# A change to a kernel

A Trainium2 kernel in Tile. Each change is traced through the code before it is run; then its result is given, and at the end why.

## The inputs

From the reference program:

~~~python
D_MODEL = 1024
BATCH = 1
SEQ = 2048
DEPTH = 2
CHUNK = 64
PLE_DIM = 256
N_A = DEPTH // 2
N_B = DEPTH - N_A
POOL_WINDOWS = (2, 4, 8, 16)
N_POOL_GROUPS = len(POOL_WINDOWS)
POOL_GROUP_DIM = D_MODEL // N_POOL_GROUPS
POOL_WMAX = max(POOL_WINDOWS)
SB_HEADS = 16
SB_HEAD_DIM = D_MODEL // SB_HEADS
SB_SCALE = SB_HEAD_DIM ** -0.5
Q_BLOCK = 128
EPS = 1e-6
kernel_name = "yoco_pool_stickbreaking_hybrid"
_drawn_inputs = setup_inputs
def setup_inputs(seed: int = 0) -> dict:
    key = jax.random.key(seed)
    ks = jax.random.split(key, 20)
    D, C = D_MODEL, POOL_GROUP_DIM
    f32 = jnp.float32
    def nrm(k, shape, fan_in, gain=1.0):
        return jax.random.normal(k, shape, f32) * (gain * fan_in ** -0.5)
    def gain(k, shape):
        return 1.0 + 0.05 * jax.random.normal(k, shape, f32)
    return {
        "x": jax.random.normal(ks[0], (BATCH, SEQ, D), f32),
        "p": jax.random.normal(ks[1], (DEPTH, BATCH, SEQ, PLE_DIM), f32),
        "a_norm": gain(ks[2], (N_A, D)),
        "a_w_in": nrm(ks[3], (N_A, D, 2 * D), D),
        "a_w_group": nrm(ks[4], (N_A, N_POOL_GROUPS, C, C), C),
        "a_scale": gain(ks[5], (N_A, D)),
        "a_w_out": nrm(ks[6], (N_A, D, D), D, 0.5),
        "kv_norm": gain(ks[7], (D,)),
        "w_kv": nrm(ks[8], (D, 2 * D), D),
        "k_norm": gain(ks[9], (SB_HEAD_DIM,)),
        "b_norm": gain(ks[10], (N_B, D)),
        "b_w_in": nrm(ks[11], (N_B, D, 2 * D), D),
        "b_q_norm": gain(ks[12], (N_B, SB_HEAD_DIM)),
        "b_w_out": nrm(ks[13], (N_B, D, D), D, 0.5),
        "ple_w": nrm(ks[14], (DEPTH, PLE_DIM, D), PLE_DIM, 0.5),
        "ple_gate_w": nrm(ks[15], (DEPTH, D, D), D),
    }
def setup_inputs(seed=0):
    import zlib
    import numpy as np
    out = dict(_drawn_inputs(seed))
    spreads = {}
    factors = {'a_norm': 3.169,
     'a_scale': 4.426,
     'kv_norm': 6.002,
     'k_norm': 8.0,
     'b_norm': 5.954,
     'b_q_norm': 8.0}
    for name, (base, spread) in spreads.items():
        noise = np.random.default_rng([zlib.crc32(name.encode()), seed]).standard_normal(out[name].shape)
        drawn = base * np.exp(spread * noise) if base else spread * noise
        out[name] = __import__('jax').numpy.asarray(drawn.astype(out[name].dtype))
    for name, factor in factors.items():
        out[name] = (out[name] * factor).astype(out[name].dtype)
    return out
~~~

## The kernel

This version passes the check below.

~~~python
import heapq
from collections import deque
from contextlib import ExitStack
import concourse.bass as bass
import concourse.tile as tile
from concourse import mybir
from concourse._compat import with_exitstack
from concourse.masks import make_identity
F32 = mybir.dt.float32
F32R = mybir.dt.float32r
AF = mybir.ActivationFunctionType
ALU = mybir.AluOpType
AX = mybir.AxisListType
P = 128
D = 1024
S = 2048
KT = D // P
NH = 16
HD = 64
W5 = 512
WB = 256
NSUB = S // W5
EPS = 1e-6
WIN = (2, 4, 8, 16)
HALO = 16
UNITS = 9
LAG_T, LAG_G = 3, 4
def f(ap):
    return ap.bitcast(F32)
@with_exitstack
def trunk_kernel(ctx, tc, x, p, a_norm, wu_t, wz_a, w_group, a_scale, a_w_out, kv_norm, w_kv,
                 k_norm, b_norm, b_w_q, b_w_z, b_q_norm, b_w_out, ple_a, ple_b, gate_a, gate_b, out):
    nc = tc.nc
    V, A, G = nc.vector, nc.scalar, nc.gpsimd
    state = {"solo": True, "boot": True, "hold": False, "turn": 0, "lo": 0, "since": 0, "until": 0, "next": 0}
    class T:
        @staticmethod
        def matmul(*a, **k):
            return held_in_order(nc.tensor.matmul(*a, **k))
        @staticmethod
        def transpose(*a, **k):
            return held_in_order(nc.tensor.transpose(*a, **k))
    def held_in_order(ins):
        return tc.keep_in_program_order(ins) if state["hold"] else ins
    waiting = []
    time = {"now": 0, "seq": 0}
    def after(n, do):
        heapq.heappush(waiting, (time["now"] + n, time["seq"], do))
        time["seq"] += 1
    def store(n, **k):
        after(n, lambda: nc.sync.dma_start(**k))
    def late(n, *todo):
        def do():
            for op in todo:
                tc.keep_in_program_order(op())
        after(n, do)
    def pass_time(n=1):
        time["now"] += n
        while waiting and waiting[0][0] <= time["now"]:
            heapq.heappop(waiting)[2]()
    def timed(gen):
        for _ in gen:
            pass_time()
            yield
    cp = ctx.enter_context(tc.tile_pool(name="cp", bufs=1))
    dram = ctx.enter_context(tc.tile_pool(name="dram", bufs=1, space=bass.MemoryType.DRAM))
    ident = cp.tile([P, P], F32, name="ident")
    make_identity(nc, ident)
    ones = cp.tile([P, 1], F32, name="ones")
    V.memset(ones, 1.0)
    floor = cp.tile([P, W5], F32, name="floor")
    V.memset(floor, 0.0)
    G.affine_select(out=floor[:, W5 - P :], in_=floor[:, W5 - P :], pattern=[[-1, P]], compare_op=ALU.is_gt,
                    fill=1.0, base=0, channel_multiplier=1)
    neghalf = cp.tile([P, 8], F32, name="neghalf")
    V.memset(neghalf, -0.5)
    rcnt = cp.tile([P, 4, HALO], F32, name="rcnt")
    for g, w in enumerate(WIN):
        V.memset(rcnt[:, g, :], 1.0 / w)
        for i in range(w - 1):
            V.memset(rcnt[:, g, i : i + 1], 1.0 / (i + 1))
    g_a = cp.tile([P, KT], F32, name="g_a")
    gains = cp.tile([P, 3 * KT], F32, name="gains")
    g_s, g_b, g_kv = (gains[:, i * KT : (i + 1) * KT] for i in range(3))
    gqk = cp.tile([P, 1], F32, name="gqk")
    gs = cp.tile([P, 2], F32, name="gs")
    halo = [[cp.tile([P, HALO], F32, name=f"halo{o}_{i}") for i in range(2)] for o in range(KT)]
    for o in range(KT):
        V.memset(halo[o][0], 0.0)
    def scratch(name, shape):
        return dram.tile(shape, F32, name=name)
    x2d = [[scratch(f"x2d{s}_{o}", [P, W5]) for o in range(KT)] for s in range(NSUB)]
    zd = [[scratch(f"zd{s}_{o}", [P, W5]) for o in range(KT)] for s in range(NSUB)]
    od = [[scratch(f"od{s}_{o}", [P, 2, W5]) for o in range(KT)] for s in range(NSUB)]
    qd = [[scratch(f"qd{s}_{h}", [2, HD, W5]) for h in range(NH)] for s in range(NSUB)]
    kd = [[scratch(f"kd{s}_{h}", [2, HD, W5]) for h in range(NH)] for s in range(NSUB)]
    vd = [[scratch(f"vd{s}_{b}", [8, P, 4, P]) for b in range(2)] for s in range(NSUB)]
    vraw = [scratch(f"vraw{b}", [S, W5]) for b in range(2)]
    pool = ctx.enter_context(tc.tile_pool(name="pool", bufs=2))
    psum = ctx.enter_context(tc.tile_pool(name="psum", bufs=2, space=bass.MemoryType.PSUM))
    def flat(tag, bufs, dt=F32):
        return lambda nm, dt=dt: pool.tile([P, W5], dt, tag=tag, name=nm, bufs=bufs)
    io = flat("io", 4)
    tmp_ = lambda nm: pool.tile([P, HALO + W5], F32, tag="tmp", name=nm, bufs=6)
    tmp = lambda nm: tmp_(nm)[:, 0:W5]
    row = flat("row", 6)
    keyt = flat("kk", 2, F32R)
    valt = flat("vv", 2, F32R)
    qryt = flat("q", 4, F32R)
    ppt = flat("pp", 8)
    pair = lambda nm: pool.tile([P, 2, W5], F32R, tag="act", name=nm, bufs=16)
    t4 = lambda nm: pool.tile([P, 2, W5], F32R, tag="t4", name=nm, bufs=4)
    att = lambda nm: pool.tile([P, 2, W5], F32R, tag="at", name=nm, bufs=3)
    def bank(tag, nm):
        return psum.tile([P, W5], F32, tag=tag, name=nm)
    def dense():
        if not state["solo"]:
            return bank("psd", "psd")
        state["turn"] += 1
        return bank(("psd", "psl", "pso")[state["turn"] % 3], "psd")
    def turned():
        return bank("psa", "pst").rearrange("q (j t) -> q j t", j=4)
    def rsqrt_mean(out_ap, ss, n, tag):
        w = ss.shape[-1]
        ms = pool.tile([P, w], F32, tag=tag + "ms", name="ms")
        G.tensor_scalar(out=ms, in0=ss, scalar1=1.0 / n, scalar2=EPS, op0=ALU.mult, op1=ALU.add)
        G.tensor_tensor(out=out_ap, in0=ms, in1=neghalf[:, 0:w], op=ALU.pow)
    def booted(ins):
        if state["boot"]:
            tc.keep_in_program_order(ins)
    def split(pr, src, lo, n=0):
        high = lambda: A.copy(out=pr[:, 0], in_=src)
        low = lambda: lo.tensor_tensor(out=pr[:, 1], in0=src, in1=f(pr[:, 0]), op=ALU.subtract)
        if n and not state["solo"]:
            late(n, high, low)
        else:
            high()
            low()
    once = {}
    plan = []
    later = []
    wq = {"out": 0, "back": 0, "cap": 1}
    held = deque()
    def put_split(pr, raw, kts, gain):
        if gain is None:
            A.copy(out=pr[:, 0], in_=raw)
            state["lo"] += 1
            (G if state["lo"] % 3 and not state["boot"] else V).tensor_tensor(out=pr[:, 1], in0=raw, in1=f(pr[:, 0]), op=ALU.subtract)
            return
        for i, kt in enumerate(kts):
            g = gain[:, kt : kt + 1]
            booted(A.activation(out=pr[:, 0, i], in_=raw[:, i], func=AF.Identity, scale=g))
            booted(V.scalar_tensor_tensor(out=pr[:, 1, i], in0=raw[:, i], scalar=g, in1=f(pr[:, 0, i]),
                                          op0=ALU.mult, op1=ALU.subtract))
    def unit(key, src, kts, n, gain, keep):
        kk = len(kts)
        pr = pool.tile([P, 2, kk, n], F32R, tag="wpair", name="wpair", bufs=UNITS)
        if key in once:
            nc.sync.dma_start(out=f(pr), in_=once[key])
            return pr, kts
        raw = io("wraw").rearrange("q (k n) -> q k n", k=kk)
        booted(nc.sync.dma_start(out=raw, in_=src[:, kts[0] : kts[-1] + 1]))
        def finish():
            put_split(pr, raw, kts, gain)
            if keep:
                store(70, out=once[key], in_=f(pr))
        if keep:
            once[key] = scratch(f"once{len(once)}", [P, 2, kk, n])
        if state["boot"]:
            later.append(finish)
        else:
            finish()
        return pr, kts
    def pump():
        while wq["out"] < len(plan) and wq["out"] - wq["back"] < wq["cap"]:
            key, src, kts, n, gain, keep = plan[wq["out"]]
            if src is None and (key not in once or wq["out"] < first_chunk):
                return
            held.append(unit(key, src, kts, n, gain, keep))
            wq["out"] += 1
    def take(n):
        pump()
        return [held.popleft() for _ in range(n)]
    def give_back():
        wq["back"] += 1
        pump()
    PAIRS = [(0, 1), (2, 3), (4, 5), (6, 7)]
    def plan_block(nm, src, b, gain=None, keep=False, order=PAIRS):
        for kts in order:
            plan.append(((nm, b, kts), None if src is None else src[b], kts, WB, gain, keep))
    def plan_wide(nm, src, b, gain, keep):
        for kt in range(KT):
            plan.append(((nm, b, kt), src[b], (kt,), W5, gain, keep))
    def plan_kvq(s, b):
        keep = s >= b
        plan_wide("q", b_w_q, b, g_b, keep)
        plan_wide("k", w_kv, b, g_kv, keep)
        plan_wide("v", w_kv, 2 + b, g_kv, keep)
    def plan_group(g):
        plan.append((("wg", g), w_group[g], (0, 1), WB, None, False))
    def plan_post():
        for b in range(4):
            plan_block("bo", b_w_out, b)
        for b in range(4):
            plan_block("bg", gate_b, b)
            plan_block("bl", ple_b, b, order=PAIRS[:1])
    for s in range(NSUB):
        for g in (3, 2, 1, 0):
            if s == 0:
                plan_group(g)
            plan_block("za", wz_a, g, g_a, True)
            plan_block("wf", None, g)
        for b in range(4):
            plan_block("ao", a_w_out, b, keep=True, order=PAIRS[::-1])
        for b in range(4):
            plan_block("ag", gate_a, b, keep=True)
            plan_block("al", ple_a, b, keep=True, order=PAIRS[:1])
        if s:
            plan_kvq(s, 0)
        for b in range(4):
            plan_block("zb", b_w_z, b, g_b, True)
        if not s:
            plan_kvq(s, 0)
        plan_kvq(s, 1)
        if s == 0:
            first_chunk = len(plan)
    for c in range(NSUB):
        plan_post()
    def product(ps, us, acts, c0, back):
        n = len(acts)
        i = 0
        for u, kts in us:
            for e, kt in enumerate(kts):
                hi, lo = (u[:, l, e, c0 : c0 + P] for l in range(2))
                T.matmul(ps, hi, acts[kt][:, 0], start=(i == 0), stop=False)
                yield
                T.matmul(ps, hi, acts[kt][:, 1], start=False, stop=False)
                yield
                i += 1
                T.matmul(ps, lo, acts[kt][:, 0], start=False, stop=(i == n))
                if back and e == len(kts) - 1:
                    give_back()
                yield
    def product2(pss, us, acts):
        n = sum(len(kts) for _, kts in us)
        i = [0, 0]
        for part, back in ((us[:-1], False), (us[-1:], True)):
            for k in range(2):
                for u, kts in part:
                    for e, kt in enumerate(kts):
                        hi, lo = (u[:, l, e, k * P : k * P + P] for l in range(2))
                        T.matmul(pss[k], hi, acts[kt][:, 0], start=(i[k] == 0), stop=False)
                        yield
                        T.matmul(pss[k], hi, acts[kt][:, 1], start=False, stop=False)
                        yield
                        i[k] += 1
                        T.matmul(pss[k], lo, acts[kt][:, 0], start=False, stop=(i[k] == n))
                        yield
        for _ in us:
            give_back()
    maps = {}
    def fold_load(g):
        raws = {}
        for h in range(2):
            for c in range(2):
                raws[c, h] = io("uraw")
                nc.sync.dma_start(out=raws[c, h], in_=wu_t[2 * g + c, :, h * W5 : (h + 1) * W5])
        fold_split(g, raws)
    def fold_split(g, raws):
        parts = maps[g] = {}
        for h in range(2):
            for c in range(2):
                hi, lo = ppt("uh", F32R), ppt("ul", F32R)
                booted(A.copy(out=hi, in_=raws[c, h]))
                booted(V.tensor_tensor(out=lo, in0=raws[c, h], in1=f(hi), op=ALU.subtract))
                parts[c, h] = (hi, lo)
    def fold(g):
        parts = maps.pop(g)
        (wg, _), = take(1)
        for kts in PAIRS:
            ps = dense().rearrange("q (e n) -> q e n", e=2)
            for e, kt in enumerate(kts):
                ks = slice(kt % 4 * P, kt % 4 * P + P)
                for c in range(2):
                    for l, r in ((0, 0), (1, 0), (0, 1)):
                        T.matmul(ps[:, e], parts[c, kt // 4][l][:, ks], wg[:, r, c],
                                 start=(c == 0 and l == r), stop=(c == 1 and r == 1))
                        yield
            pr = pool.tile([P, 2, 2, WB], F32R, tag="wpair", name="wpair", bufs=UNITS)
            for e, kt in enumerate(kts):
                gn = g_a[:, kt : kt + 1]
                booted(A.activation(out=pr[:, 0, e], in_=ps[:, e], func=AF.Identity, scale=gn))
                booted(V.scalar_tensor_tensor(out=pr[:, 1, e], in0=ps[:, e], scalar=gn, in1=f(pr[:, 0, e]),
                                              op0=ALU.mult, op1=ALU.subtract))
            assert plan[wq["out"]][0] == ("wf", g, kts) and wq["out"] - wq["back"] < UNITS
            held.append((pr, kts))
            wq["out"] += 1
            d = once["wf", g, kts] = scratch(f"wf{g}_{kts[0]}", [P, 2, 2, WB])
            store(60, out=d, in_=f(pr))
        give_back()
    def bcast(r, nm):
        ps = turned()
        for j in range(4):
            T.transpose(ps[:, j, :], r[:, j : j + 1].to_broadcast([P, P]), ident)
        rb = pool.tile([P, W5], F32, tag="rb", name="rb" + nm, bufs=2)
        A.copy(out=rb, in_=ps.rearrange("q j t -> q (j t)"))
        return rb
    def token_norm(total, nm):
        ps = turned()
        for j in range(4):
            T.matmul(ps[:, 0, j : j + 1], total[:, j * P : (j + 1) * P], ones, start=True, stop=True)
        return rooted(ps, nm)
    def rooted(ps, nm):
        ss = pool.tile([P, 4], F32, tag="ss" + nm, name="ss")
        A.copy(out=ss, in_=ps[:, 0, 0:4])
        r = pool.tile([P, 4], F32, tag="r" + nm, name="r")
        rsqrt_mean(r, ss, D, nm)
        return r
    def gather_squares(ck, nm, o, src):
        if o == 0:
            ck[nm] = pool.tile([P, W5], F32, tag="acc", name="acc", bufs=1)
            A.activation(out=ck[nm], in_=src, func=AF.Square)
            return
        sq = tmp("sq")
        A.activation(out=sq, in_=src, func=AF.Square)
        G.tensor_tensor(out=ck[nm], in0=ck[nm], in1=sq, op=ALU.add)
    chunk = [{} for _ in range(NSUB)]
    first_x, first_u = [], {}
    def load_first():
        two = [t4("u0") for _ in range(2)]
        for h in range(2):
            for c in range(2):
                first_u[c, h] = f(two[h])[:, c]
                ins = (nc.scalar if c else nc.sync).dma_start(out=first_u[c, h],
                                                             in_=wu_t[6 + c, :, h * W5 : (h + 1) * W5])
                if not c:
                    booted(ins)
            if h == 0:
                pump()
        nc.scalar.dma_start(out=g_a, in_=a_norm)
        for o in range(KT):
            xin = (qryt, ppt, keyt, valt)[(0, 2, 0, 3, 0, 2, 0, 3)[o]]("xin", F32)
            ins = (nc.scalar if o == 1 else nc.sync).dma_start(out=xin, in_=x[o * P : (o + 1) * P, 0:W5])
            if o != 1:
                booted(ins)
            first_x.append(xin)
            if o in (3, 5, 7):
                wq["cap"] += 1
                pump()
        wq["cap"] = UNITS
        pump()
    def cast_first(os):
        for o in os:
            pr = pair("xp")
            booted(A.copy(out=pr[:, 0], in_=first_x[o]))
            booted(V.tensor_tensor(out=pr[:, 1], in0=first_x[o], in1=f(pr[:, 0]), op=ALU.subtract))
            chunk[0].setdefault("x", []).append(pr)
    def square_first(i):
        if i == 0:
            chunk[0]["sums"] = turned()
        sq = tmp("sq")
        booted(A.activation(out=sq, in_=first_x[i], func=AF.Square))
        for j in range(4):
            T.matmul(chunk[0]["sums"][:, 0, j : j + 1], sq[:, j * P : (j + 1) * P], ones,
                     start=(i + j == 0), stop=(i == KT - 1 and j == 3))
    def root_first():
        chunk[0]["r1"] = rooted(chunk[0].pop("sums"), "x")
    def norm_first():
        chunk[0]["rb1"] = bcast(chunk[0].pop("r1"), "x")
    def warm():
        ps = bank("pso", "warm")
        for _ in range(3):
            T.matmul(ps, ident, floor, start=True, stop=True)
    def boot():
        state["hold"] = True
        load_first()
        warm()
        later.pop(0)()
        fold_split(3, first_u)
        run = fold(3)
        def folds(n):
            for _ in range(n):
                next(run, None)
        cast_first(range(4))
        folds(13)
        later.pop(0)()
        cast_first((4, 5))
        later.pop(0)()
        cast_first((6, 7))
        later.pop(0)()
        later.pop(0)()
        folds(36)
        for dst, v in ((g_s, a_scale), (g_b, b_norm), (g_kv, kv_norm), (gs[:, 0:1], k_norm), (gs[:, 1:2], b_q_norm)):
            nc.sync.dma_start(out=dst, in_=v)
        booted(V.scalar_tensor_tensor(out=gqk, in0=gs[:, 1:2], scalar=HD ** -0.5, in1=gs[:, 0:1],
                                      op0=ALU.mult, op1=ALU.mult))
    def prep(s):
        ck = chunk[s]
        ck["x"] = []
        for o in range(KT):
            xin = io("xin")
            nc.sync.dma_start(out=xin, in_=x[o * P : (o + 1) * P, s * W5 : (s + 1) * W5])
            pr = pair("xp")
            split(pr, xin, G)
            ck["x"].append(pr)
            gather_squares(ck, "acc1", o, xin)
            yield
        r = token_norm(ck["acc1"], "x")
        yield
        ck["rb1"] = bcast(r, "x")
        yield
    def silu(ps, rb):
        zr, sg = tmp("zr"), tmp("sg")
        V.tensor_tensor(out=zr, in0=ps, in1=rb, op=ALU.mult)
        A.activation(out=sg, in_=zr, func=AF.Sigmoid)
        G.tensor_tensor(out=zr, in0=zr, in1=sg, op=ALU.mult)
        return zr
    def pooled(s, o, ps, zr):
        ck, g = chunk[s], o // 2
        win = WIN[g]
        ub, us = tmp_("ub"), tmp_("us")
        G.tensor_copy(out=ub[:, 0:HALO], in_=halo[o][s % 2])
        V.tensor_tensor(out=ub[:, HALO:], in0=ps, in1=ck["rb1"], op=ALU.mult)
        G.tensor_copy(out=halo[o][(s + 1) % 2], in_=ub[:, W5 : W5 + HALO])
        cur, lo, sh = ub, 0, 1
        while sh < win:
            lo += sh
            n = HALO + W5 - sh
            V.tensor_tensor(out=us[:, lo:][:, ::-1], in0=cur[:, lo:][:, ::-1], in1=cur[:, lo - sh : n][:, ::-1],
                            op=ALU.add)
            cur, sh = us, sh * 2
        if s == 0:
            t0 = pool.tile([P, HALO], F32, tag="t0", name="t0")
            V.tensor_tensor(out=t0, in0=us[:, HALO : 2 * HALO], in1=rcnt[:, g], op=ALU.mult)
        po = us[:, HALO:]
        V.scalar_tensor_tensor(out=po, in0=po, scalar=1.0 / win, in1=ub[:, HALO:], op0=ALU.mult, op1=ALU.subtract)
        if s == 0:
            V.tensor_tensor(out=po[:, 0:HALO], in0=t0, in1=ub[:, HALO : 2 * HALO], op=ALU.subtract)
        V.scalar_tensor_tensor(out=po, in0=po, scalar=g_s[:, o : o + 1], in1=zr, op0=ALU.mult, op1=ALU.mult)
        pr = pair("mp")
        split(pr, po, G if o > 1 else V, 10)
        ck["m"][o] = pr
    def hooked(gen, hooks):
        for n, _ in enumerate(gen):
            for h in hooks.get(n, ()):
                h()
            yield
    def mixer_first():
        ck = chunk[0]
        ck["m"] = {}
        us = take(4)
        pss = [dense(), dense()]
        yield from product(pss[0], us, ck["x"], 0, 0)
        hooks = {15 + 3 * i: [lambda i=i: square_first(i)] for i in range(3)}
        yield from hooked(product(pss[1], us, ck["x"], P, 1), hooks)
        us = take(4)
        zs = []
        hooks = {3 * i: [lambda i=i: square_first(3 + i)] for i in range(5)}
        hooks[12] += [root_first] + later
        later.clear()
        hooks |= {21: [norm_first], 22: [lambda: zs.extend(silu(ps, ck["rb1"]) for ps in pss)]}
        for k in range(2):
            ps = dense()
            yield from hooked(product(ps, us, ck["x"], k * P, k), {} if k else hooks)
            pooled(0, 6 + k, ps, zs[k])
        state["boot"] = state["hold"] = False
        fold_load(2)
        while later:
            later.pop(0)()
    def mixer(s):
        ck = chunk[s]
        if s == 0:
            yield from mixer_first()
        else:
            ck["m"] = {}
        for g in (3, 2, 1, 0)[s == 0 :]:
            if s == 0:
                yield from fold(g)
            us, zs = take(4), []
            for k in range(2):
                ps = dense()
                yield from product(ps, us, ck["x"], k * P, k)
                zs.append(silu(ps, ck["rb1"]))
            if s == 0 and g:
                fold_load(g - 1)
            us = take(4)
            for k in range(2):
                ps = dense()
                yield from product(ps, us, ck["x"], k * P, k)
                pooled(s, 2 * g + k, ps, zs[k])
    def out_steps(acts, residual):
        res, ahead = [], deque()
        def request(o):
            if o < KT:
                xr = io("xr")
                nc.sync.dma_start(out=xr, in_=residual(o))
                ahead.append(xr)
        request(0)
        request(1)
        for b in range(4):
            us = take(4)
            pss = [dense(), dense()] if b == 0 else []
            if pss:
                yield from product2(pss, us, acts)
            for k in range(2):
                if pss:
                    ps = pss[k]
                else:
                    ps = dense()
                    yield from product(ps, us, acts, k * P, k)
                xr = ahead.popleft()
                request(2 * b + k + 2)
                V.tensor_tensor(out=xr, in0=ps, in1=xr, op=ALU.add)
                pr = pair("x1")
                split(pr, xr, V if k else G, 7)
                res.append(pr)
        return res
    def load_ple(l, c):
        ple = []
        for k in range(2):
            pin = io("pin")
            nc.sync.dma_start(out=pin, in_=p[l, k * P : (k + 1) * P, c * W5 : (c + 1) * W5])
            pr = pair("ple")
            split(pr, pin, V)
            ple.append(pr)
        return ple
    def gate_steps(x1, ple, put, ahead=lambda: None):
        for b in range(4):
            us, ul = take(4), take(1)
            if b == 1:
                ahead()
            pss = [dense(), dense()] if b == 0 else []
            if pss:
                yield from product2(pss, us, x1)
            for k in range(2):
                o = 2 * b + k
                xj = tmp("xj")
                G.tensor_tensor(out=xj, in0=f(x1[o][:, 0]), in1=f(x1[o][:, 1]), op=ALU.add)
                if pss:
                    ps = pss[k]
                else:
                    ps = dense()
                    yield from product(ps, us, x1, k * P, k)
                sg = tmp("sg")
                A.activation(out=sg, in_=ps, func=AF.Sigmoid)
                pl = dense()
                yield from product(pl, ul, ple, k * P, k)
                V.tensor_tensor(out=sg, in0=pl, in1=sg, op=ALU.mult)
                V.tensor_tensor(out=sg, in0=sg, in1=xj, op=ALU.add)
                put(o, sg)
    lag = []
    STEPS = []
    for j in (0, 2):
        STEPS += [(j, kt) for kt in range(4)]
        STEPS += [(j + i, kt + 4 * (1 - i)) for kt in range(4) for i in (1, 0)]
        STEPS += [(j + 1, kt) for kt in range(4, KT)]
    def kvq(s, kind, b):
        ck = chunk[s]
        us = take(KT)
        banks, early = {}, []
        for j, kt in STEPS:
            tk = slice(j * P, (j + 1) * P)
            if kt == 0:
                banks[j] = dense()
            u = us[kt][0]
            for xh, wh in ((0, 0), (1, 0), (0, 1)):
                T.matmul(banks[j], ck["x2"][kt][:, xh, tk], u[:, wh, 0], start=(kt == 0 and xh == wh),
                         stop=(kt == KT - 1 and wh == 1))
                if j == 3 and wh:
                    give_back()
                yield
            calm = state["solo"] or 7 <= state["since"] <= state["until"] - 3
            if lag and calm and time["now"] >= max(state["next"], lag[0][0]):
                lag.pop(0)[1]()
                state["next"] = time["now"] + 9
            if kt < KT - 1:
                continue
            done = [(j, banks.pop(j))]
            if "r2" not in ck:
                qs = row("qs")
                A.copy(out=qs, in_=done[0][1])
                early.append((j, qs))
                if j == 0:
                    continue
                ck["r2"] = token_norm(ck["acc2"], "y")
                done = early
            if kind == "v" and j == 3:
                while lag:
                    lag.pop(0)[1]()
            for i, ps in done:
                rj = ck["r2"][:, i : i + 1]
                (valued if kind == "v" else keyed)(s, kind, b, i, ps, rj)
    def valued(s, kind, b, j, ps, rj):
        vr = row("vr")
        A.activation(out=vr, in_=ps, func=AF.Identity, scale=rj)
        vs = tmp("vs")
        r0 = s * W5 + j * P
        store(6, out=vraw[b][r0 : r0 + P], in_=vr)
        def shifted():
            if r0:
                nc.sync.dma_start(out=vs, in_=vraw[b][r0 - 1 : r0 + P - 1])
                return
            V.memset(vs[0:1], 0.0)
            for lo, hi in ((0, 112), (112, P - 1)):
                nc.sync.dma_start(out=vs[lo + 1 : hi + 1], in_=vraw[b][lo:hi])
        after(16, shifted)
        after(38, lambda: differences(s, b, j, vr, vs))
    def differences(s, b, j, vr, vs):
        G.tensor_tensor(out=vs, in0=vs, in1=vr, op=ALU.subtract)
        vs = vs.rearrange("q (h d) -> q h d", d=HD)
        vv = t4("vv").rearrange("q l (h d) -> q (l h d)", d=HD).rearrange("q (h l d) -> q h l d", l=2, d=HD)
        late(10, lambda: A.copy(out=vv[:, :, 0, :], in_=vs),
             lambda: V.tensor_tensor(out=vv[:, :, 1, :], in0=vs, in1=f(vv[:, :, 0, :]), op=ALU.subtract))
        store(22, out=vd[s][b][:, :, j, :].rearrange("h q n -> q h n"),
              in_=f(vv).rearrange("q h e d -> q h (e d)"))
    def keyed(s, kind, b, j, ps, rj):
        qs = row("qs")
        q8 = qs.rearrange("q (h d) -> q h d", d=HD)
        A.activation(out=qs, in_=ps, func=AF.Identity, scale=rj)
        sq = tmp("sqq")
        A.activation(out=sq, in_=qs, func=AF.Square)
        ss = pool.tile([P, 8], F32, tag="ssq", name="ssq")
        rq = pool.tile([P, 8], F32, tag="rq", name="rq")
        V.tensor_reduce(out=ss, in_=sq.rearrange("q (h d) -> q h d", d=HD), op=ALU.add, axis=AX.X)
        rsqrt_mean(rq, ss, HD, "q")
        V.tensor_tensor(out=q8, in0=q8, in1=rq.unsqueeze(2).to_broadcast([P, 8, HD]), op=ALU.mult)
        rows = chunk[s].setdefault((kind, b), [])
        rows.append(qs)
        if j < 3:
            return
        def finish(m):
            pt = turned()
            for i in range(4):
                T.transpose(pt[:, i, :], rows[i][:, m * P : (m + 1) * P], ident)
            pt = pt.rearrange("q j t -> q (j t)")
            hl = t4("hl")
            A.activation(out=f(hl[:, 1]), in_=pt, func=AF.Identity, scale=1.0 if kind == "k" else gqk)
            A.copy(out=hl[:, 0], in_=f(hl[:, 1]))
            G.tensor_tensor(out=hl[:, 1], in0=f(hl[:, 1]), in1=f(hl[:, 0]), op=ALU.subtract)
            for e in range(2):
                store(18, out=(kd if kind == "k" else qd)[s][8 * b + 2 * m + e].rearrange("l d n -> d l n"),
                      in_=f(hl)[e * HD : (e + 1) * HD])
        for m in range(4):
            lag.append((time["now"] + 34, lambda m=m: finish(m)))
    def every(gen, n, side):
        i = 0
        for _ in gen:
            i += 1
            if i % n == 0:
                next(side, None)
            yield
    def put_x2(s):
        ck = chunk[s]
        ck["x2"] = []
        def put(o, t):
            store(12, out=x2d[s][o], in_=t)
            pr = pair("x2")
            split(pr, t, V, 5)
            ck["x2"].append(pr)
            gather_squares(ck, "acc2", o, t)
        return put
    def gate_z(s):
        ck = chunk[s]
        def put(o, zr):
            sg = tmp("sg")
            A.activation(out=sg, in_=zr, func=AF.Sigmoid)
            G.tensor_tensor(out=zr, in0=zr, in1=sg, op=ALU.mult)
            store(20, out=zd[s][o], in_=zr)
        first = []
        if "r2" in ck:
            ck["rb2"] = bcast(ck["r2"], "y")
        else:
            us = take(4)
            pss = [dense(), dense()]
            yield from product2(pss, us, ck["x2"])
            for k in range(2):
                zr = row("zr")
                A.copy(out=zr, in_=pss[k])
                first.append(zr)
            ck["r2"] = token_norm(ck["acc2"], "y")
        for b in range(1 if first else 0, 4):
            us = take(4)
            for k in range(2):
                o = 2 * b + k
                ps = dense()
                for i, _ in enumerate(product(ps, us, ck["x2"], k * P, k)):
                    if first and o == 2 and i == 20:
                        ck["rb2"] = bcast(ck["r2"], "y")
                    if first and o in (2, 3) and i == 21:
                        zr = first[o - 2]
                        V.tensor_tensor(out=zr, in0=zr, in1=ck["rb2"], op=ALU.mult)
                        put(o - 2, zr)
                    yield
                zr = tmp("zr")
                V.tensor_tensor(out=zr, in0=ps, in1=ck["rb2"], op=ALU.mult)
                put(o, zr)
    marks = set()
    def first_part(s):
        ck = chunk[s]
        yield from mixer(s)
        x1 = yield from out_steps(ck["m"], lambda o: x[o * P : (o + 1) * P, s * W5 : (s + 1) * W5])
        ple = load_ple(0, s)
        yield from gate_steps(x1, ple, put_x2(s))
        ck["side"] = prep(s + 1) if s + 1 < NSUB else iter(())
        if not s:
            yield from every(gate_z(s), 48, ck["side"])
        for kind in "qkv":
            yield from every(kvq(s, kind, 0), 48, ck["side"])
        after(60, lambda: marks.add((s, 0)))
        if s:
            yield from every(gate_z(s), 48, ck["side"])
    def second_part(s):
        ck = chunk[s]
        for kind in "qkv":
            if kind == "v" and s + 1 == NSUB:
                load_heads(0, KT)
            yield from every(kvq(s, kind, 1), 96, ck["side"])
        for _ in ck["side"]:
            pass
        after(60, lambda: marks.add((s, 1)))
    heads = {}
    def load_heads(c, n):
        og = heads.setdefault(c, [])
        for h2 in range(len(og), n):
            pr = last.get("pair") if (c, h2) == (NSUB - 1, KT - 1) else None
            if pr is None:
                pr = pair("og")
                nc.sync.dma_start(out=f(pr), in_=od[c][h2])
            og.append(pr)
    def post(c):
        load_heads(c, KT)
        x3 = yield from out_steps(heads[c], lambda o: x2d[c][o])
        ple = load_ple(1, c)
        ahead = (lambda: load_heads(c + 1, 6)) if c + 2 < NSUB else lambda: None
        yield from gate_steps(x3, ple, lambda o, t: store(
            14, out=out[o * P : (o + 1) * P, c * W5 : (c + 1) * W5], in_=t), ahead)
    def stream():
        yield from first_part(0)
        for c in range(NSUB):
            yield from second_part(c)
            if c < NSUB - 1:
                yield from first_part(c + 1)
        for c in range(NSUB - 1):
            yield from post(c)
    kept = []
    def keep(key, src, kts):
        raw = io("kraw").rearrange("q (k n) -> q k n", k=2)
        nc.sync.dma_start(out=raw, in_=src[:, kts[0] : kts[-1] + 1])
        pr = t4("kp").rearrange("q l (k n) -> q l k n", k=2)
        put_split(pr, raw, kts, None)
        d = once[key] = scratch(f"once{len(once)}", [P, 2, 2, WB])
        store(44, out=d, in_=f(pr))
    for b in range(4):
        for kts in PAIRS:
            kept.append((("bo", b, kts), b_w_out[b], kts))
            kept.append((("bg", b, kts), gate_b[b], kts))
        kept.append((("bl", b, PAIRS[0]), ple_b[b], PAIRS[0]))
    def load_q(c, h):
        qa, qb = qryt("qa"), qryt("qb")
        nc.sync.dma_start(out=f(qa), in_=qd[c][h].rearrange("l d n -> (l d) n"))
        left = [0, 1]
        def swap():
            while left:
                l = left.pop()
                tc.keep_in_program_order(A.copy(out=qb[(1 - l) * HD : (2 - l) * HD], in_=qa[l * HD : (l + 1) * HD]))
        return qa, qb, swap
    def load_k(kc, h):
        kk = keyt("kk")
        nc.sync.dma_start(out=f(kk), in_=kd[kc][h].rearrange("l d n -> (l d) n"))
        return kk
    def load_v(kc, h):
        vv = valt("vv").rearrange("q (k n) -> q k n", k=4)
        nc.sync.dma_start(out=f(vv), in_=vd[kc][h // 8][h % 8])
        return vv
    def load_ends(c, b):
        en = pool.tile([P, 4, 4], F32, tag="en", name="en")
        for j in range(4):
            nc.sync.dma_start(out=en[:, :, j], in_=vraw[b][c * W5 + j * P + P - 1].rearrange("(m q) -> q m", q=P))
        return en
    last = {}
    ends = {}
    def front(st, j):
        w = (j + 1) * P if st["diag"] else W5
        r0 = W5 - w
        ps = bank("psl", "psl")
        qs = slice(j * P, (j + 1) * P)
        (qa, qb, swap), kk = st["q"], st["k"]
        swap()
        T.matmul(ps[:, :w], qa[:, qs], kk[:, :w], start=True, stop=False)
        T.matmul(ps[:, :w], qb[:, qs], kk[:, :w], start=False, stop=True)
        pp = ppt("pp")
        A.activation(out=pp[:, r0:], in_=ps[:, :w], func=AF.Sigmoid, scale=-1.0)
        def scan():
            least = floor[:, r0:][:, ::-1] if st["diag"] else floor[:, 0:1].to_broadcast([P, w])
            V.tensor_tensor_scan(out=pp[:, r0:][:, ::-1], data0=pp[:, r0:][:, ::-1], data1=least,
                                 initial=1.0 if st["diag"] else st["carry"][j], op0=ALU.mult, op1=ALU.max)
            st["carry"][j] = pp[:, r0 : r0 + 1]
            st["a"].append((pp, r0))
        return scan
    def turn(st, kt):
        j0 = kt if st["diag"] else 0
        pt = bank("psa", "psa")
        for j in range(j0, 4):
            pp, r0 = st["a"][j]
            T.transpose(pt[:, j * P : (j + 1) * P], pp[:, r0 + kt * P : r0 + (kt + 1) * P], ident)
        at = att("at")
        cs = slice(j0 * P, W5)
        A.copy(out=at[:, 0, cs], in_=pt[:, cs])
        st["at"][kt] = at
        return lambda: V.tensor_tensor(out=at[:, 1, cs], in0=pt[:, cs], in1=f(at[:, 0, cs]), op=ALU.subtract)
    def gather(st, kt):
        cs = slice((kt if st["diag"] else 0) * P, W5)
        if st["diag"] and kt == 0:
            st["o"].append(bank("pso", "pso"))
        if st["last"] and kt == 1 and st["h"] % 2:
            st["zt"] = io("zt")
            nc.sync.dma_start(out=st["zt"], in_=zd[st["c"]][st["h"] // 2])
        po, at, vv = st["o"][0], st["at"].pop(kt), st["v"]
        T.matmul(po[:, cs], vv[:, kt, :], at[:, 0, cs], start=(st["diag"] and kt == 0), stop=False)
        T.matmul(po[:, cs], vv[:, kt, :], at[:, 1, cs], start=False, stop=(st["last"] and kt == 3))
        if st["last"] and kt == 3:
            half, os, c, h2 = st["h"] % 2, st["os"], st["c"], st["h"] // 2
            mine, other = slice(half * HD, (half + 1) * HD), slice((1 - half) * HD, (2 - half) * HD)
            A.copy(out=os[mine], in_=po[other])
            V.tensor_tensor(out=os[mine], in0=po[mine], in1=os[mine], op=ALU.add)
            if half:
                gated(c, h2, os, st["zt"])
    def gated(c, h2, os, zt):
        for j in range(4):
            js = slice(j * P, (j + 1) * P)
            A.activation(out=os[:, js], in_=os[:, js], func=AF.Identity, bias=ends[c, h2 // 4][:, h2 % 4, j : j + 1])
        G.tensor_tensor(out=os, in0=os, in1=zt, op=ALU.mult)
        pr = t4("op")
        split(pr, os, G)
        if (c, h2) == (NSUB - 1, KT - 1):
            last["pair"] = pr
        else:
            store(20, out=od[c][h2], in_=f(pr))
    slots = [(c, h, kc) for c in range(NSUB) for h in range(NH) for kc in range(c, -1, -1)]
    active, head = {}, {}
    run = timed(stream())
    def until(mark):
        while mark not in marks:
            next(run)
    queries = {}
    def begin(i):
        c, h, kc = slots[i]
        until((c, h // 8))
        if kc == c:
            if h % 8 == 0:
                ends[c, h // 8] = load_ends(c, h // 8)
            os = head["os"] if h % 2 else pool.tile([P, W5], F32, tag="os", name="os", bufs=2)
            head.clear()
            head.update(q=queries.pop((c, h), None) or load_q(c, h), carry=[None] * 4, o=[], os=os)
        active[i] = dict(head, c=c, h=h, k=load_k(kc, h), diag=kc == c, last=kc == 0, a=[], at={})
    def begin_v(i):
        c, h, kc = slots[i]
        active[i]["v"] = load_v(kc, h)
    def rate(i):
        c = slots[min(i, len(slots) - 1)][0]
        parts = 66 + (0, 0, -8, -5.5)[c]
        return (parts * 24.0) / (64 * (c + 1) - (5 if c < NSUB - 1 else 0))
    boot()
    until((0, 0))
    state["solo"], state["hold"] = False, True
    begin(0)
    for _ in range(44):
        next(run)
    owed = 0.0
    count = 0
    def fill(share):
        nonlocal owed, count
        owed += share
        state["since"], state["until"] = 0, int(owed)
        while owed >= 1.0:
            state["since"] += 1
            next(run, None)
            owed -= 1.0
            count += 1
            if count % 54 == 0 and kept and (1, 1) in marks:
                keep(*kept.pop(0))
    for n in range(2 * len(slots) + LAG_G + 1):
        i, j = divmod(n, 2)
        i2, j2 = divmod(n - LAG_T, 2)
        i3, j3 = divmod(n - LAG_G, 2)
        both = lambda h: (2 * h, 2 * h + 1)
        if 0 <= i3 < len(slots):
            for kt in both(j3):
                gather(active[i3], kt)
            if j3:
                active.pop(i3)
        lows = [turn(active[i2], kt) for kt in both(j2)] if 0 <= i2 < len(slots) else []
        scans = []
        if i < len(slots):
            if j == 0 and i + 1 < len(slots):
                begin(i + 1)
            elif j == 0:
                load_heads(NSUB - 1, 6)
            scans = [front(active[i], jj) for jj in both(j)]
            st = active[i]
            if st["diag"] and j == 0 and st["h"] % 8 < 7 and st["c"]:
                queries[st["c"], st["h"] + 1] = load_q(st["c"], st["h"] + 1)
            if j and i + 1 < len(slots):
                active[i + 1]["q"][2]()
        if j2 == 1 and -1 <= i2 < len(slots) - 1:
            begin_v(i2 + 1)
        for do in lows + scans:
            do()
        fill(2 * rate(i))
    for _ in run:
        pass
    pass_time(100)
    load_heads(NSUB - 1, KT)
    state["solo"], state["hold"] = True, False
    for _ in timed(post(NSUB - 1)):
        pass
    pass_time(100)
    assert not kept and wq["out"] == len(plan)
_OUTS = [((1024, 2048), 'float32')]
def _laid_out(inputs):
    import numpy as np
    def blocks(w, n):
        k, cols = w.shape
        return w.reshape(k // 128, 128, cols // n, n).transpose(2, 1, 0, 3)
    def column(v):
        return v.reshape(-1, 128).T
    a = {k: np.asarray(v) for k, v in inputs.items()}
    a_in, b_in = a["a_w_in"][0], a["b_w_in"][0]
    group = a["a_w_group"][0]
    return {
        "x": a["x"][0].T,
        "p": a["p"][:, 0].transpose(0, 2, 1),
        "a_norm": column(a["a_norm"][0]),
        "wu_t": a_in[:, :1024].T.reshape(8, 128, 1024),
        "wz_a": blocks(a_in[:, 1024:], 256),
        "a_w_group": np.concatenate([blocks(g, 256) for g in group]),
        "a_scale": column(a["a_scale"][0]),
        "a_w_out": blocks(a["a_w_out"][0], 256),
        "kv_norm": column(a["kv_norm"]),
        "w_kv": blocks(a["w_kv"], 512),
        "k_norm": column(np.tile(a["k_norm"], 2)),
        "b_norm": column(a["b_norm"][0]),
        "b_w_q": blocks(b_in[:, :1024], 512),
        "b_w_z": blocks(b_in[:, 1024:], 256),
        "b_q_norm": column(np.tile(a["b_q_norm"][0], 2)),
        "b_w_out": blocks(a["b_w_out"][0], 256),
        "ple_a": blocks(a["ple_w"][0], 256),
        "ple_b": blocks(a["ple_w"][1], 256),
        "gate_a": blocks(a["ple_gate_w"][0], 256),
        "gate_b": blocks(a["ple_gate_w"][1], 256),
    }
def kernel(**inputs):
    import numpy as _np
    import concourse.bacc as _bacc
    import concourse.tile as _tile
    from concourse import mybir as _mybir
    from concourse.bass_utils import run_bass_kernel_spmd as _run
    nc = _bacc.Bacc("TRN2", target_bir_lowering=False, num_devices=1)
    arrays, args = {}, []
    for name, a in _laid_out(inputs).items():
        a = _np.ascontiguousarray(a)
        arrays[f"in_{name}_dram"] = a
        args.append(nc.dram_tensor(f"in_{name}_dram", a.shape, _mybir.dt.from_np(a.dtype), kind="ExternalInput").ap())
    for i, (shape, dtype) in enumerate(_OUTS):
        dt = _mybir.dt.from_np(_np.dtype(dtype))
        args.append(nc.dram_tensor(f"out_{i}_dram", shape, dt, kind="ExternalOutput").ap())
    with _tile.TileContext(nc, schedule_with_timeline_sim=True) as tc:
        trunk_kernel(tc, *args)
    r = _run(nc, [arrays], core_ids=[0])
    got = tuple(r.results[0][f"out_{i}_dram"] for i in range(len(_OUTS)))
    return _np.ascontiguousarray(got[0].T)[None]
~~~

## The check

Each version is built for the chip and then run in the instruction-level simulator with its race detector on. The run must end, and the outputs must be finite and agree with the reference within bounds. A version can fail by a data race, a semaphore race, a deadlock, NaN or inf, wrong values, a read of memory that it has not written, or a refusal by the build. The simulator fills memory that was never written with NaN and refuses most reads of bytes that still belong to an earlier tile. Tile gives a tile its slot at its first write; tiles of one tag take their slots in the order in which the code first writes them, while other ready work may be reordered; a deadlock over slots is found when the kernel is built.

## Change 1, to the kernel above

~~~diff
--- before.py
+++ after.py
@@ -100,7 +100,13 @@
     psum = ctx.enter_context(tc.tile_pool(name="psum", bufs=2, space=bass.MemoryType.PSUM))
     def flat(tag, bufs, dt=F32):
         return lambda nm, dt=dt: pool.tile([P, W5], dt, tag=tag, name=nm, bufs=bufs)
-    io = flat("io", 4)
+    io_ = flat("io", 4)
+    ring = deque([None] * 4, maxlen=4)
+    def io(nm, owner=None):
+        if ring[0] is not None:
+            settle(ring[0])
+        ring.append(owner)
+        return io_(nm)
     tmp_ = lambda nm: pool.tile([P, HALO + W5], F32, tag="tmp", name=nm, bufs=6)
     tmp = lambda nm: tmp_(nm)[:, 0:W5]
     row = flat("row", 6)
@@ -141,15 +147,16 @@
     later = []
     wq = {"out": 0, "back": 0, "cap": 1}
     held = deque()
+    held_split = tc.keep_in_program_order
     def put_split(pr, raw, kts, gain):
         if gain is None:
-            A.copy(out=pr[:, 0], in_=raw)
+            held_split(A.copy(out=pr[:, 0], in_=raw))
             state["lo"] += 1
             (G if state["lo"] % 3 and not state["boot"] else V).tensor_tensor(out=pr[:, 1], in0=raw, in1=f(pr[:, 0]), op=ALU.subtract)
             return
         for i, kt in enumerate(kts):
             g = gain[:, kt : kt + 1]
-            booted(A.activation(out=pr[:, 0, i], in_=raw[:, i], func=AF.Identity, scale=g))
+            held_split(A.activation(out=pr[:, 0, i], in_=raw[:, i], func=AF.Identity, scale=g))
             booted(V.scalar_tensor_tensor(out=pr[:, 1, i], in0=raw[:, i], scalar=g, in1=f(pr[:, 0, i]),
                                           op0=ALU.mult, op1=ALU.subtract))
     def unit(key, src, kts, n, gain, keep):
@@ -158,7 +165,7 @@
         if key in once:
             nc.sync.dma_start(out=f(pr), in_=once[key])
             return pr, kts
-        raw = io("wraw").rearrange("q (k n) -> q k n", k=kk)
+        raw = io("wraw", pr).rearrange("q (k n) -> q k n", k=kk)
         booted(nc.sync.dma_start(out=raw, in_=src[:, kts[0] : kts[-1] + 1]))
         def finish():
             put_split(pr, raw, kts, gain)
@@ -169,8 +176,14 @@
         if state["boot"]:
             later.append(finish)
         else:
+            unsplit[id(pr)] = finish
+            after(14, lambda: settle(pr))
+        return pr, kts
+    unsplit = {}
+    def settle(pr):
+        finish = unsplit.pop(id(pr), None)
+        if finish:
             finish()
-        return pr, kts
     def pump():
         while wq["out"] < len(plan) and wq["out"] - wq["back"] < wq["cap"]:
             key, src, kts, n, gain, keep = plan[wq["out"]]
@@ -230,6 +243,7 @@
         n = len(acts)
         i = 0
         for u, kts in us:
+            settle(u)
             for e, kt in enumerate(kts):
                 hi, lo = (u[:, l, e, c0 : c0 + P] for l in range(2))
                 T.matmul(ps, hi, acts[kt][:, 0], start=(i == 0), stop=False)
@@ -247,6 +261,7 @@
         for part, back in ((us[:-1], False), (us[-1:], True)):
             for k in range(2):
                 for u, kts in part:
+                    settle(u)
                     for e, kt in enumerate(kts):
                         hi, lo = (u[:, l, e, k * P : k * P + P] for l in range(2))
                         T.matmul(pss[k], hi, acts[kt][:, 0], start=(i[k] == 0), stop=False)
@@ -409,11 +424,16 @@
         yield
         ck["rb1"] = bcast(r, "x")
         yield
+    def gated_late(zr, sg):
+        n = 0 if state["solo"] else 5
+        late(n, lambda: A.activation(out=sg, in_=zr, func=AF.Sigmoid))
+        after(n, lambda: G.tensor_tensor(out=zr, in0=zr, in1=sg, op=ALU.mult))
+        if not n:
+            pass_time(0)
     def silu(ps, rb):
         zr, sg = tmp("zr"), tmp("sg")
         V.tensor_tensor(out=zr, in0=ps, in1=rb, op=ALU.mult)
-        A.activation(out=sg, in_=zr, func=AF.Sigmoid)
-        G.tensor_tensor(out=zr, in0=zr, in1=sg, op=ALU.mult)
+        gated_late(zr, sg)
         return zr
     def pooled(s, o, ps, zr):
         ck, g = chunk[s], o // 2
@@ -563,6 +583,7 @@
             if kt == 0:
                 banks[j] = dense()
             u = us[kt][0]
+            settle(u)
             for xh, wh in ((0, 0), (1, 0), (0, 1)):
                 T.matmul(banks[j], ck["x2"][kt][:, xh, tk], u[:, wh, 0], start=(kt == 0 and xh == wh),
                          stop=(kt == KT - 1 and wh == 1))
@@ -583,6 +604,8 @@
                 if j == 0:
                     continue
                 ck["r2"] = token_norm(ck["acc2"], "y")
+                if s:
+                    lag.append((time["now"] + 20, lambda: ck.update(rb2=bcast(ck["r2"], "y"))))
                 done = early
             if kind == "v" and j == 3:
                 while lag:
@@ -609,9 +632,9 @@
         G.tensor_tensor(out=vs, in0=vs, in1=vr, op=ALU.subtract)
         vs = vs.rearrange("q (h d) -> q h d", d=HD)
         vv = t4("vv").rearrange("q l (h d) -> q (l h d)", d=HD).rearrange("q (h l d) -> q h l d", l=2, d=HD)
-        late(10, lambda: A.copy(out=vv[:, :, 0, :], in_=vs),
+        late(12, lambda: A.copy(out=vv[:, :, 0, :], in_=vs),
              lambda: V.tensor_tensor(out=vv[:, :, 1, :], in0=vs, in1=f(vv[:, :, 0, :]), op=ALU.subtract))
-        store(22, out=vd[s][b][:, :, j, :].rearrange("h q n -> q h n"),
+        store(24, out=vd[s][b][:, :, j, :].rearrange("h q n -> q h n"),
               in_=f(vv).rearrange("q h e d -> q h (e d)"))
     def keyed(s, kind, b, j, ps, rj):
         qs = row("qs")
@@ -663,13 +686,10 @@
         ck = chunk[s]
         def put(o, zr):
             sg = tmp("sg")
-            A.activation(out=sg, in_=zr, func=AF.Sigmoid)
-            G.tensor_tensor(out=zr, in0=zr, in1=sg, op=ALU.mult)
-            store(20, out=zd[s][o], in_=zr)
+            gated_late(zr, sg)
+            store(24, out=zd[s][o], in_=zr)
         first = []
-        if "r2" in ck:
-            ck["rb2"] = bcast(ck["r2"], "y")
-        else:
+        if "r2" not in ck:
             us = take(4)
             pss = [dense(), dense()]
             yield from product2(pss, us, ck["x2"])
@@ -864,8 +884,10 @@
     until((0, 0))
     state["solo"], state["hold"] = False, True
     begin(0)
-    for _ in range(44):
+    for i in range(44):
         next(run)
+        if i == 24:
+            active[0]["q"][2]()
     owed = 0.0
     count = 0
     def fill(share):
~~~

### Trace

Step 1. The hunks in order.
- `io` becomes a wrapper with a four-entry `ring`; before a fifth tile it calls `settle` on the owner four requests back. Tag `io`, 4 slots.
- `put_split`: the high copies go through `held_split = tc.keep_in_program_order`.
- `unit`: passes `pr` as owner; outside boot the split is deferred into `unsplit[id(pr)]`, with a timer of 14.
- `product`, `product2`, `kvq`: `settle(u)` before a weight's matmuls.
- `gated_late`: the sigmoid and multiply are deferred 5 ticks when not solo; used by `silu` and `gate_z`'s `put`.
- `kvq`: for s>0 a `lag` entry builds `rb2`; `gate_z` no longer builds it there.
- `differences`: 10 to 12, store 22 to 24. `zd` store 20 to 24.
- `begin(0)`: an early swap at i == 24.

Step 2. Are all names bound at call time? `io` calls `settle`, defined later in the same function; the first `io` call is in `load_first` through `pump`, after all definitions. `unsplit` likewise. `ring = deque([None]*4, maxlen=4)`: `ring[0]` is the owner four back; append drops it. The fifth request settles the first. Bound.

Step 3. Does a deferred split read its raw tile after the slot is reused? Raw k sits in one of 4 slots; request k+4 settles owner k before the new tile is written, so the read of raw k is traced before the first write of tile k+4. Requests with no owner (`uraw`, `xr`, `pin`, `xin`, `zt`, `kraw`) append None and read their tiles as before. One caveat is that `split(pr, xin, G)` reads at once or, with n, late; in `out_steps` `split(pr, xr, V if k else G, 7)` is late, but that is unchanged and Tile's release depends on all accessors in the trace. Would a read traced after the next tile's write occur there? `xr` split after 7 ticks, while the next `io` requests now arrive at the same times as before, because `io` requests are still made inside `unit`. Not altered.

Step 4. Can `settle` re-enter? `finish` calls `put_split` and `store`, which pushes to the heap; no `io`. `pop` comes before `finish`, so each split runs once. During `pass_time` the timer lambda calls `settle`, which pushes at now+70; the loop tolerates it. The name `id(pr)`: could an id be recycled? The `after` lambda and `finish` both hold `pr`, so while the entry is in `unsplit` the object lives. A late timer whose `pr` is settled still holds `pr` itself, so its id is not reused before the timer fires. Closed by `after(14, lambda: settle(pr))`.

Step 5. Does `settle(u)` find the key in the consumers? `held` carries `(pr, kts)` and `us` unpacks `u, kts`; `u` is the same `pr` object. `kvq` uses `us[kt][0]`. `fold` does `(wg, _), = take(1)` with no settle. For group 3, boot splits it through `later`. For g = 2, 1, 0 the unit `("wg", g)` is created by `pump` with `key not in once`, `src` given.

Step 6. So who splits wg for g=2? In `plan`, s=0: `wg3, za3 x4, wf3 x4, wg2, za2 x4, wf2 ...`. `wf` entries have src None, so `pump` returns there until the key is in `once`, and during the first chunk (`wq["out"] < first_chunk`) always returns; `fold` advances `out` itself. After fold(3) pushes the four wf3, out = 9, and out - back: back is 1 at the end of that fold. cap 9, so wg2 can be pumped once out - back < 9: 9-1 = 8, so `give_back` pumps wg2 immediately, still in boot, where `later` receives its finish. `mixer_first` hooks add `later` at n 12, then `later.clear()`; the list is copied by `+=`. Group 2's finish is thus in those hooks or in the final `while later` loop, and the za2 units pumped by give_backs in boot also.

Then wg1: it follows wf2 in the plan. fold(2) ends by appending its last wf2 and calling `give_back()`, which pumps wg1 if out - back < 9, with boot false. Its split is then deferred 14 ticks. fold(1) comes after za2 and wf2 products: 4 products of 24 yields each, so 96 ticks if the generator is timed. `run = timed(stream())` calls `pass_time()` per yield, and `until((0, 0))` drives it in the first phase, so 14 ticks pass before fold(1). Is wg1 perhaps pumped later? Its pump position: after fold(2), out = 18, and back = give_backs so far. Consumed by then: wg3, za3 x4, wf3 x4, wg2 = 10, so out - back is 8 and wg1 goes out at once; then za1 follow as za2 units are returned. The same for g=0. So 14 ticks elapse before fold reads `wg[:, r, c]`, well inside 96. Also `fold_load(g-1)` requests four `io` tiles, which would settle it as well. Closed by those ticks.

Step 7. Is wg2 surely split before fold(2)? The `while later: later.pop(0)()` at the end of `mixer_first` follows `fold_load(2)`. Raws in `later` use `io("wraw", pr)`; `settle` on them finds nothing in `unsplit` and does nothing. The old code had the same shape: `fold_load(2)` requests 4 `io` tiles while `later` may be pending. Are there splits in `later` left there at that point? Hooks at 12 run the earlier ones and clear. After boot's fold(3) finishes: `later` at that time holds what was pumped since. Product index 12 in the wf3 hooks' product is k=0 with back=0; the four wf3 give_backs come in k=1, after the clear: would they pump za2 units into `later`, just before `fold_load` demands 4 io slots? Tile's slot wait would concern tile reuse with reads traced later. The plan counts: at the k=0 point out = 10 and back = 5 (wg3, za3 x4), so wg2, then za2 pumped with out up to 14, all before the hook. The next entry is wf2, src None, where `pump` returns. So `later` is empty at the end. Closed by `if src is None and (... wq["out"] < first_chunk): return`.

Step 8. Ordering of kept-in-program-order copies: `held_split` now constrains every high copy of `put_split`. On ScalarE it is now kept, as the late copies and swaps are. Can a held copy wait on something traced later? Its inputs are the raw DMA, traced earlier, and the `wpair` slot, whose earlier tile's matmuls are traced before `give_back`. `pr`'s first write is now in the deferred finish, whereas a keyed reload writes `pr` at once. So within tag `wpair` the first writes can occur out of tile() order: unit A (deferred), unit B (`once` hit, DMA at once). Slots go by first writes in code order; the count of live tiles stays at most 9 by `cap`. But B may write before A, taking the slot A would have had. At B's first write the tiles holding slots are fewer than 9, as out - back < 9 counts A too. Does a returned unit have all its matmuls traced? `product` calls `give_back()` after the last matmul; `product2` after all; `kvq` on j == 3. `give_back` per u, order irrelevant. In `fold`, `give_back` after the last piece. Closed.

Step 9. `silu` now defers the in-place multiply of `zr`. Who reads `zr` next? `pooled(s, 2*g+k, ps, zs[k])` after at least one further `product` of 24 yields, for zs[1] in exactly 24 ticks plus; 5 < 24. For `mixer_first`, solo gives n = 0 and `pass_time(0)` runs the heap at once. This `pass_time(0)` can nest inside a hook, not inside another `pass_time`. In order: `late` with seq lower than `after`, same time, so sigmoid precedes multiply. But entries due earlier pop first: none remain. `tmp` ring 6: zr and sg, sg's first write deferred 5 ticks, during which other `tmp` tiles may be written. Readers of sg are traced with the write. `zr` lives for two products, with 2 zr + ub + us + sg's: 5 or 6; in pooled for k=0, zs both live, ub, us: 4. That was so before.

Step 10. `gate_z` with s>0: `rb2` comes from a `lag` entry appended at the first `kvq` (kind q). `ck["rb2"]` read first in `gate_z(s)` after the three kvqs b=0; the v pass drains `lag` at j == 3 (`while lag`). So it is present. `bcast` reads `r2` with `rb` tag 2 bufs: rb1 of s, rb2 of s, and rb1 of s+1 from `prep(s+1)`, interleaved each 48 ticks. Sequence by first write: rb1(s), rb2(s), rb1(s+1), rb2(s+1). rb2(s) formerly preceded or followed rb1(s+1)? `prep(s+1)` takes 10 nexts at every 48 yields. Each kvq is 4*8*3 = 96 yields, so three kvqs give 6 nexts, then gate_z's 192 yields give 4: the tenth is rb1(s+1). Thus rb1(s+1) comes at the end of gate_z; rb2(s) is earlier both ways, and rb1(s) is dead by then. When rb1(s+1) takes rb1(s)'s slot nothing waits wrongly. Closed.

Step 11. PSUM: the lag call uses `turned()`, tag `psa`, 2 bufs, traced from within `next(run)` as before for `finish`. `bcast` transposes are held in program order, while `A.copy` to `rb` is free. `r` came from `token_norm`, traced earlier, 20 ticks before, whose A, G chain depends only on earlier work. Two `psa` tiles live by the `turn` pair: lows run before `fill`. Readers are traced. Closed. The capture `ck` is the kvq local of that s.

Step 12. `gate_z` `put` deferral: `zr` multiply at 5, store at 24. Is `zd` read in time? `gather` reads `zd` at last kc; mark (s,0) is set 60 ticks after the b=0 kvqs, and for s>0 `gate_z` follows it, 192 yields plus 24. The zd load for h=1 of chunk c occurs after c+1 slots of its two heads; store timings moved only 4 ticks. For c=1 head 1's last slot is the 4th slot; per slot 4*rate = 4*(66*24)/(123) ≈ 51 ticks. The front reaches kc==0 of h=1 at slot 3 of the chunk, so the gather is about 260 ticks after the chunk began. But when did the stream pass gate_z(1)? The stream runs ahead by the rate calibration; only `until((c, h//8))` is guaranteed. The mark's timer 60 puts the guarantee at o=0 done (24 yields + 24 = 48). Head 1 needs zd[1][0] only, and the gather is ≥100 ticks later; head 2h2+1 needs o=h2, each 24 ticks against 4 slots × 51. A DRAM read before its write would need a lag of hundreds. Closed.

Step 13. `differences`: split at 12, store at 24. Vd read begins after `after(60, mark)`; v j=3 is the last: 38+24 = 62 ticks from `valued`. `valued` for j=3 is called after the last yield of the kvq, so at tick t; the mark is pushed at t or t+1 with 60, so due at 60 or 61. Was 38+22 = 60 before. `valued` runs after the last `yield` resumes, with no further yield before `after(60, ...)` in `first_part`: same `now`. `differences` at t+38 pushes its store at t+62; the mark fires at t+60. Is vd read before t+62? At c=0 `begin(0)` loads q, k and the ends, not `vd`, and 44 further `next(run)` calls follow. Elsewhere `begin(i+1)` runs at n = 2i, while `begin_v(i2 + 1)` for that slot runs at n = 2i+4, after four `fill` calls of more than ten ticks each. The store at t+62 is therefore written into the program before `vd` is read. Closed by `if j2 == 1`, and the same holds for b=1.

Step 14. Does the early swap duplicate work? `left.pop()` empties the list at i == 24, so `front`'s `swap()` does nothing. `qa` is loaded in `begin(0)`. Closed.

Step 15. The `io` count once more, by liveness rather than by ring. In `out_steps` at s=0 two `xr` are live; `give_back` comes every 6 ticks, so w1, w2, w3 may be requested within 14. At w3 the ring is [xr, xr, w1, w2]; `ring[0]` is None and nothing settles. Five tiles then want four slots. w3's DMA waits for a slot; w1's release needs only its split, coded up to 14 ticks later. Does that split depend on w3? Its inputs are w1's DMA and a `wpair` slot counted by `cap`. The kept instructions ahead of it include older splits; nothing there reads w3. The w3 DMA is outside boot, so it is not itself kept, and other ready work may pass it. No cycle follows from the printed lines, though the scheduler's handling is unseen.

Step 16. Reloads: `once[key]` is set at request while its store comes, outside boot, up to 84 ticks later. A key first made in chunk s is requested again a chunk later, hundreds of ticks on. Closed by the plan order.

Step 17. No certain fault stands. The riskiest new access is the deferred read of a raw `io` tile, closed by `settle(ring[0])` and the 14-tick timer. The residual doubt is slot pressure ending in a deadlock at build. The forecast is a pass.

Verdict before the run: it passes the check (chance of passing: 75 in 100).

### Result

The version passed the check.

## Why change 1 passed

A near version deadlocked:

~~~text
DeadlockException: Deadlock detected!
Tile xin_3184 (needed by I-3185, InstDMACopy from kernel.py::411) is waiting for a slot of tag 'io' of pool 'pool' (bufs=4); all of that tag's slots are held by wraw_3156, wraw_3165, wraw_3172, wraw_3181.
Tile pst_3319 (needed by I-3320, InstMatmult from kernel.py::42) is waiting for a slot of tag 'psa' of pool 'psum' (bufs=2); all of that tag's slots are held by pst_3249, pst_3278.
If the tiles on a line above must be live at the same time, raise bufs= for their tag or give some of them another tag.
  line 983, in kernel: with _tile.TileContext(nc, schedule_with_timeline_sim=True) as tc:
~~~

From that version to this one:

~~~diff
--- before.py
+++ after.py
@@ -101,5 +101,11 @@
     def flat(tag, bufs, dt=F32):
         return lambda nm, dt=dt: pool.tile([P, W5], dt, tag=tag, name=nm, bufs=bufs)
-    io = flat("io", 4)
+    io_ = flat("io", 4)
+    ring = deque([None] * 4, maxlen=4)
+    def io(nm, owner=None):
+        if ring[0] is not None:
+            settle(ring[0])
+        ring.append(owner)
+        return io_(nm)
     tmp_ = lambda nm: pool.tile([P, HALO + W5], F32, tag="tmp", name=nm, bufs=6)
     tmp = lambda nm: tmp_(nm)[:, 0:W5]
@@ -160,5 +166,5 @@
             nc.sync.dma_start(out=f(pr), in_=once[key])
             return pr, kts
-        raw = io("wraw").rearrange("q (k n) -> q k n", k=kk)
+        raw = io("wraw", pr).rearrange("q (k n) -> q k n", k=kk)
         booted(nc.sync.dma_start(out=raw, in_=src[:, kts[0] : kts[-1] + 1]))
         def finish():
~~~

The risky place is the deferred weight split. `unit` now traces the raw load at once but leaves its readers to `after(14, lambda: settle(pr))`, so up to 14 ticks of other code lie between. Tag `io` has 4 slots, and its tiles are first written in code order. If four raw tiles are loaded and unsplit when a fifth `io` tile is written, that tile needs a slot whose release comes from a split written later.

The new `io` prevents this: `if ring[0] is not None: settle(ring[0])` writes the split of the unit four requests back before the fifth tile is made. `io("wraw", pr)` names that owner.

The near version lacks only these lines. Its message shows the case: `xin_3184` waits for tag `io`, and all four slots are held by `wraw_3156`, `wraw_3165`, `wraw_3172` and `wraw_3181`. The second line, `pst_3319` waiting for `psa`, is numbered after `xin_3184`, as are both holders of that tag, so it is likely a consequence of the first wait. Likely the high copies, kept in program order by `held_split`, stand behind earlier ScalarE work that waits for `xin_3184`; the message does not print that link. The slot rule comes from the check's statement; the slots and holders come from the message.

On a chip. No chip run of this version is shown, and a pass in the simulator leaves that open.

The trace in hindsight. The forecast was right. Step 3 decided it: request k+4 settles owner k first, which is what the near version lacks.

Step 15 holds: its ring [xr, xr, w1, w2] plus w3 does make five, the owner four back is None, and the two `xr` tiles are read only after this product or a later one, so w1's split, coded after w3, is the next to free a slot. The pass shows that this wait closes no cycle.

Step 9 is false in "for zs[1] in exactly 24 ticks plus": `pooled` reads `zs[1]` after both products of the second loop, 48 ticks after its `silu`, and `zs[0]` is also read 48 ticks after its own. The 5-tick delay is inside either number.

Step 10's counts hold: `prep` yields eight times for x, then once after `token_norm`, and builds `rb1` on the tenth resume; `STEPS` has 32 entries of three yields each, which is 96. The open doubt over slot deadlock is settled by the result.

To carry over. When a change defers the only reader of a tile whose load is still issued at once, check that the reader is written before the tag's slots run out, here before the fifth `io` tile of four slots, or that the wait closes no cycle.
